# A change to a kernel

A Trainium2 kernel in raw Bass. Each change is traced through the code before it is run; then its result is given, and at the end why.

## The inputs

From the reference program:

~~~python
D_MODEL = 1024
BATCH = 1
SEQ = 1024
DEPTH = 2
GRID_W = 64
CTX_LEN = 256
F32 = jnp.float32
ALPHA = (2.0 * DEPTH) ** 0.25
BETA = (8.0 * DEPTH) ** -0.25
LN_EPS = 1e-5
NORM_EPS = 1e-6
NEG = -1e30
GLA_HEADS = 4
GLA_DK = 64
GLA_DV = 128
GLA_RANK = 16
GLA_TAU = 16.0
GLA_CHUNK = 64
NA_HEADS = 8
NA_DH = 64
NA_KH = 8
NA_KW = 16
ML_HEADS = 4
ML_DQK = 64
ML_DV = 128
ML_CHUNK = 64
SW_HEADS = 8
SW_KV_HEADS = 2
SW_DH = 64
SW_WINDOW = 128
SW_BLOCK = 128
ROPE_BASE = 10000.0
GLA_W = GLA_HEADS * GLA_DV
NA_W = NA_HEADS * NA_DH
ML_W = ML_HEADS * ML_DV
SW_W = SW_HEADS * SW_DH
EVEN_SPLITS = (GLA_HEADS * GLA_DK, GLA_HEADS * GLA_DK, GLA_W, GLA_W, 2 * GLA_RANK, NA_W, NA_W, NA_W, NA_W)
ODD_SPLITS = (ML_HEADS * ML_DQK, ML_HEADS * ML_DQK, ML_W, ML_W, 4 * ML_HEADS, SW_W, SW_KV_HEADS * SW_DH, SW_KV_HEADS * SW_DH, SW_W)
EVEN_IN = sum(EVEN_SPLITS)
ODD_IN = sum(ODD_SPLITS)
EVEN_OUT = GLA_W + NA_W
ODD_OUT = ML_W + SW_W
N_EVEN = (DEPTH + 1) // 2
N_ODD = DEPTH // 2
def setup_inputs(seed: int = 0) -> dict:
    key = jax.random.key(seed)
    ks = jax.random.split(key, 20)
    def nrm(k, shape, scale):
        return jax.random.normal(k, shape, F32) * scale
    ml_base = jnp.stack([jnp.full((ML_HEADS,), -1.0, F32), jnp.linspace(3.0, 6.0, ML_HEADS, dtype=F32)])
    return {
        'x': nrm(ks[0], (BATCH, SEQ, D_MODEL), 1.0),
        'c': nrm(ks[1], (BATCH, D_MODEL), 1.0),
        'ctx': nrm(ks[2], (BATCH, CTX_LEN, D_MODEL), 1.0),
        'c_ctx': nrm(ks[3], (D_MODEL,), 1.0),
        'w_ada': nrm(ks[4], (DEPTH, D_MODEL, 3 * D_MODEL), 0.5 * D_MODEL ** -0.5),
        'b_ada': nrm(ks[5], (DEPTH, 3 * D_MODEL), 0.02),
        'ln_g': 1.0 + nrm(ks[6], (DEPTH, D_MODEL), 0.02),
        'ln_b': nrm(ks[7], (DEPTH, D_MODEL), 0.02),
        'w_in_even': nrm(ks[8], (N_EVEN, D_MODEL, EVEN_IN), D_MODEL ** -0.5),
        'w_out_even': nrm(ks[9], (N_EVEN, EVEN_OUT, D_MODEL), BETA * EVEN_OUT ** -0.5),
        'gla_gate_w': nrm(ks[10], (N_EVEN, 2, GLA_RANK, GLA_HEADS * GLA_DK), GLA_RANK ** -0.5),
        'gla_gate_b': 2.0 + nrm(ks[11], (N_EVEN, 2, GLA_HEADS * GLA_DK), 0.1),
        'gla_norm_g': 1.0 + nrm(ks[12], (N_EVEN, GLA_W), 0.02),
        'na_rpb': nrm(ks[13], (N_EVEN, NA_HEADS, 2 * NA_KH - 1, 2 * NA_KW - 1), 0.1),
        'w_in_odd': nrm(ks[14], (N_ODD, D_MODEL, ODD_IN), D_MODEL ** -0.5),
        'w_out_odd': nrm(ks[15], (N_ODD, ODD_OUT, D_MODEL), BETA * ODD_OUT ** -0.5),
        'ml_gate_b': ml_base[None, None] + nrm(ks[16], (N_ODD, 2, 2, ML_HEADS), 0.1),
        'ml_norm_g': 1.0 + nrm(ks[17], (N_ODD, ML_W), 0.02),
        'sw_sink': nrm(ks[18], (N_ODD, SW_HEADS), 0.5),
    }
def setup_inputs(seed=0):
    import zlib
    import numpy as np
    out = dict(_drawn_inputs(seed))
    spreads = {}
    factors = {'ctx': 3.936,
     'c_ctx': 3.433,
     'b_ada': 6.716,
     'gla_gate_w': 4.282,
     'gla_gate_b': 8.0,
     'gla_norm_g': 38.57,
     'na_rpb': 64.0,
     'ml_norm_g': 60.042,
     'sw_sink': 64.0}
    for name, (base, spread) in spreads.items():
        noise = np.random.default_rng([zlib.crc32(name.encode()), seed]).standard_normal(out[name].shape)
        drawn = base * np.exp(spread * noise) if base else spread * noise
        out[name] = jnp.asarray(drawn.astype(out[name].dtype))
    for name, factor in factors.items():
        out[name] = (out[name] * factor).astype(out[name].dtype)
    return out
~~~

## The kernel

This version passes the check below. Parts that the changes do not touch are left out, as marked.

~~~python
from contextlib import ExitStack
import numpy as np
import concourse.bass as bass
from concourse import mybir
ALU = mybir.AluOpType
ACT = mybir.ActivationFunctionType
AX_X = mybir.AxisListType.X
F32 = mybir.dt.float32
P = 128
D = 1024
KT = D // P
LAT = 1024
CTX = 256
T = CTX + LAT
NT = T // P
CT = CTX // P
DEPTH = 2
ALPHA = (2.0 * DEPTH) ** 0.25
LN_EPS = 1e-5
RMS_EPS = 1e-6
GLA_TAU = 16.0
CHUNK = 64
GRID_W = 64
ROWS = LAT // GRID_W
DH = 64
QSCALE = DH ** -0.5
NEG = -1e30
LOWEST = -3.0e38
FULL_BIAS = 14 * GRID_W
MID_BIAS = 9 * GRID_W
BIAS = FULL_BIAS + MID_BIAS
VW = 129
GATE_ROWS = 64
WBUFS = 5
CHUNKS_ALL = [(0, CTX), (CTX, 512), (CTX + 512, 512)]
CHUNKS_LAT = CHUNKS_ALL[1:]
CONST = {}
# ... lines 38 to 42 left out
CONST_W = _off
SEL_AT = 2 * LAT
TABLES_W = SEL_AT + 12 * P
COLS = {}
# ... lines 47 to 51 left out
COLS_W = _off
def units_even(j):
    out = []
    for t in range(2, NT):
        r = 2 * (t - CT)
        rs = min(max(r - 4, 0), ROWS - 8)
        middle = r >= 4 and r + 1 <= ROWS - 4 and rs == r - 4
        n = (9 if middle else 8) * GRID_W
        off = FULL_BIAS if middle else (rs - r + 7 - 1) * GRID_W
        for hh in range(2):
            out.append((hh, t, CTX + rs * GRID_W, n, off))
    for t in range(CT):
        for hh in range(2):
            out.append((hh, t, 0, 0, 0))
    return out
def units_odd(j):
    out = []
    for t in range(2, NT):
        lo, hi = max(t - 1, 2), min(t + 2, NT)
        for hh in range(2):
            out.append((hh, t, lo * P, (hi - lo) * P, (lo - (t - 1)) * P))
    return out
def scan_order(d):
    if d == 0:
        return list(range(NT))
    return list(range(CT - 1, -1, -1)) + list(range(NT - 1, CT - 1, -1))
class Slot:
    pass
def interleave(main, filler):
    out, done, other = [], 0, 0
    def under_way():
        return 0 < done < len(filler) and filler[done][0] == "mm" and filler[done][7] > 0
    for i, s in enumerate(main):
        if s[0] == "lin_turn" and under_way():
            while other and under_way():
                out.append(filler[done])
                done += 1
            other += under_way()
        out.append(s)
        while done < (i + 1) * len(filler) // len(main):
            out.append(filler[done])
            done += 1
            other = other if under_way() else 0
    return out
def project(kind, dest, chunks):
    out = []
    for t0, n in chunks:
        bank, stage = Slot(), Slot()
        out += [("mm", kind, dest, t0, n, bank, stage, part) for part in range(4)]
        if dest in ("v0", "v1", "v", "vv"):
            out.append(("vturn", kind, dest, t0, n, Slot(), stage))
        if dest in ("rq", "kk") and t0 >= CTX:
            out.append(("rope", kind, dest, t0, n, Slot(), stage))
    return out
def attention(l, j, units):
    main, n = [], len(units)
    def scores(i):
        return [(kind, ("att", l, j, i), units[i]) for kind in ("scores", "softmax")] if i < n else []
    main += scores(0) + scores(1)
    for i, unit in enumerate(units):
        uid = ("att", l, j, i)
        main += [("ptrans", uid, unit)] + scores(i + 2) + [("pv", uid, unit)]
        if unit[0] == 1:
            main.append(("yout", uid, unit))
    return main
def scan(l, p):
    steps = [dict(l=l, p=p, i=i, t=(scan_order(0)[i], scan_order(1)[i]), wanted=(l == 0 or i >= CT))
             for i in range(NT)]
    for q in steps:
        q["second"] = q["t"][0] in scan_order(1)[:q["i"]]
        assert q["second"] == (q["t"][1] in scan_order(0)[:q["i"]])
    main = []
    for x in range(NT + 2):
        now, one, two = (steps[y] if 0 <= y < NT else None for y in (x, x - 1, x - 2))
        if now and l == 0:
            main.append(("lin_gate", now))
        if one:
            main.append(("lin_scale", one))
        if two:
            main += [("lin_inside", two), ("lin_chunk", two, 0), ("lin_chunk", two, 1), ("lin_out", two)]
        if now and l == 0:
            main.append(("lin_log", now))
        if one:
            main += [("lin_mul", one), ("lin_attend", one)]
        if two and two["second"] and two["wanted"]:
            main += [("lin_norm", two), ("lin_turn", two, Slot())]
    return main
def ada(l, tiles):
    return [("ada", l, f, Slot()) for f in tiles]
def qkv(group, j, chunks_q=CHUNKS_ALL):
    out = []
    for w in (("q", "k", "v") if group == "na" else ("q", "k", "v0", "v1")):
        out += project((group, j, w), w, chunks_q if w == "q" else CHUNKS_ALL)
    return out
def make_schedule():
    s = [("setup",)] + ada(0, range(16)) + [("modulate",)]
    s += project(("lr",), "lr", CHUNKS_ALL) + qkv("gla", 0)
    s += interleave(scan(0, 0), qkv("gla", 1) + ada(0, range(16, 24)))
    s += interleave(scan(0, 1), qkv("na", 0) + ada(1, range(24)))
    for j in range(4):
        if j < 3:
            fill = qkv("na", j + 1)
        else:
            fill = project(("gate", 0, 0), "gate", CHUNKS_ALL) + project(("gate", 0, 1), "gate", CHUNKS_ALL)
        s += interleave(attention(0, j, units_even(j)), fill)
    for f in range(2, 8):
        s += project(("gate", 0, f), "gate", CHUNKS_ALL)
    for f in range(8):
        s += project(("out", 0, f), "out", CHUNKS_ALL)
    s += [("norm", 0, c) for c in range(3)]
    s += project(("gates",), "gates", CHUNKS_ALL)
    s += [("rows",)]
    s += qkv("ml", 0, CHUNKS_LAT)
    s += [("rows_turn", t, Slot()) for t in range(NT)]
    s += interleave(scan(1, 0), qkv("ml", 1, CHUNKS_LAT))
    fill = project(("sw", 0, "k"), "kk", CHUNKS_ALL) + project(("sw", 0, "v"), "vv", CHUNKS_ALL)
    s += interleave(scan(1, 1), fill + project(("sw", 0, "q"), "rq", CHUNKS_LAT))
    for j in range(4):
        fill = project(("sw", j + 1, "q"), "rq", CHUNKS_LAT) if j < 3 else []
        s += interleave(attention(1, j, units_odd(j)), fill + project(("gate", 1, j), "gate", CHUNKS_LAT))
    for f in range(4, 8):
        s += project(("gate", 1, f), "gate", CHUNKS_LAT)
    for f in range(8):
        s += project(("out", 1, f), "out", CHUNKS_LAT)
    s += [("norm", 1, c) for c in range(1, 3)]
    banks, stages, out = {}, {}, []
    for st in s:
        st = list(st)
        at = {"mm": 5, "vturn": 5, "rope": 5, "ada": 3, "lin_turn": 2, "rows_turn": 2}.get(st[0])
        if at is not None:
            st[at] = banks.setdefault(st[at], len(banks))
        if st[0] in ("mm", "vturn", "rope"):
            staged = st[2] in ("v0", "v1", "v", "vv", "gate") or (st[2] in ("rq", "kk") and st[3] >= CTX)
            st[6] = stages.setdefault(st[6], len(stages)) if staged else None
        out.append(tuple(st))
    return out
SCHEDULE = make_schedule()
PLAN = []
# ... lines 190 to 193 left out
WEIGHT_AT = {k: n for n, k in enumerate(PLAN)}
RESID = [s for s in SCHEDULE if s[0] == "mm" and s[2] == "out" and s[7] == 0]
RESID_AT = {(s[1][1], s[1][2], s[3]): i for i, s in enumerate(RESID)}
STAGED = {s[6]: s for s in SCHEDULE if s[0] == "mm" and s[7] == 0 and s[6] is not None}
N_UNITS = (20, 16)
def pair_slot(kind):
    order = [("gla", 0), ("gla", 1), ("na", 0), ("na", 1), ("na", 2), ("na", 3), ("ml", 0), ("ml", 1),
             ("sw", 0), ("sw", 1), ("sw", 2), ("sw", 3)]
    n = order.index(kind[:2])
    return n % 2, (order[n - 2] if n >= 2 else None)
def readers(pair):
    if pair[0] in ("gla", "ml"):
        return [("lin_pe", pair[0] == "ml", pair[1]), ("lin_dve", pair[0] == "ml", pair[1])]
    return [("att_pe", int(pair[0] == "sw"), pair[1])]
def key_chunks(unit):
    hh, t, k0, nk, _o = unit
    full = [(o, P, (k0 + o) // P) for o in range(0, nk - nk % P, P)]
    ctx = [(nk + o, P, o // P) for o in range(0, CTX, P)]
    part = [(nk - nk % P, nk % P, (k0 + nk - nk % P) // P)] if nk % P else []
    return full + ctx + part
def before(uid, n=1):
    _, l, j, i = uid
    i += j * N_UNITS[l] - n
    return None if i < 0 else ("att", l, i // N_UNITS[l], i % N_UNITS[l])
def unit_of(uid):
    return (units_even if uid[1] == 0 else units_odd)(uid[2])[uid[3]]
class Counts:
    def __init__(self, known, sems):
        self.known, self.sems, self.now, self.new = known, sems, {}, {}
    def up(self, name, *keys, by=1):
        self.now[name] = self.now.get(name, 0) + by
        for key in keys:
            assert key not in self.new, key
            self.new[key] = (name, self.now[name])
        return self.sems[name], by
    def at(self, key):
        name, value = self.known[key] if self.known is not None else ("vector_done", 1)
        return self.sems[name], value
    def last(self, name):
        return self.sems[name], self.now[name]
SEMS = (["pool_done", "tensor_done", "vector_done", "scalar_done", "constants_loaded", "x_loaded", "tables_loaded", "spill_done",
         "out_done", "residual_loaded0", "residual_loaded1", "bias_loaded0", "bias_loaded1"]
        + [f"weight_loaded{i}" for i in range(WBUFS)])
def build(nc, a, known):
    with ExitStack() as stack:
        def sb(name, shape):
            return stack.enter_context(nc.sbuf_tensor(name, shape, F32))
        def bank(name, n=1):
            return stack.enter_context(nc.psum_tensor(name, [P, n * 512], F32))
        sems = {n: stack.enter_context(nc.semaphore(n)) for n in SEMS}
        c = Counts(known, sems)
        at, up = c.at, c.up
        hT = sb("hT", [P, KT, T])
        yT = sb("yT", [P, KT, T])
        weights = sb("weights", [P, WBUFS, KT, P])
        pair = sb("pair", [P, 2, 2 * T + NT * 2 * VW])
        kvT = sb("kvT", [P, T])
# ... lines 251 to 254 left out
        mods = sb("mods", [P, 2, 24, 2])
# ... lines 256 to 263 left out
        PJ = [bank("proj0"), bank("proj1")]
        SC = bank("scores", 2)
        TP = [bank("turned0"), bank("turned1")]
        OV = bank("values")
        MI = bank("misc")
        def const(name):
            o, n = CONST[name]
            return consts[:, o:o + n]
        def col(name, i, n=1):
            o = COLS[name][0] + i
            return cols[:, o:o + n]
        ident = const("ident")
        def pq(slot):
            return pair[:, slot, 0:T]
        def pk(slot):
            return pair[:, slot, T:2 * T]
        def pv(slot):
            return pair[:, slot, 2 * T:].rearrange("p (t h w) -> p t h w", t=NT, h=2)
        def lin_slot(l, p):
            return pair_slot(("ml" if l else "gla", p))[0]
        def att_slot(l, j):
            return pair_slot(("sw" if l else "na", j))[0]
# ... lines 286 to 288 left out
        LIN = ({"g": 0, "na": 2, "eb0": 4, "eb1": 6, "enb": 8, "ekd": 10, "kin": 12, "kd": 14, "qin": 18, "at": 22},
               {"eb0": 0, "eb1": 2, "w": 4, "qz": 8, "kd": 14, "qin": 18, "at": 22})
        def lin(l, name, n=2):
            o = LIN[l][name] * P
            return work[:, o:o + n * P]
        def decays(q):
            return lin(q["l"], f"eb{q['i'] % 2}")
        def tiles(ap):
            return ap.rearrange("p (x n) -> p x n", n=P)
# ... lines 298 to 302 left out
        def two(ap):
            return ap.rearrange("p (h n) -> p h n", h=2)
        def by_dir(ap):
            return ap.rearrange("p (d h n) -> p d h n", d=2, h=2)
        def over_heads(ap):
            return two(ap).unsqueeze(2).broadcast_to([P, 2, 2, P])
        def y_block(p, t):
            return yT[:, 2 * p:2 * p + 2, t * P:(t + 1) * P]
        def chunk_no(t0):
            return [x[0] for x in CHUNKS_ALL].index(t0)
        def sum_bank(t0):
            return [SC[:, 0:512], SC[:, 512:1024], TP[0][:, :]][chunk_no(t0)]
        def square_bank(ci):
            return [MI, OV, TP[1]][ci]
        def step_before(q, first=0):
            l, p, i = q["l"], q["p"], q["i"]
            if i > first:
                return l, p, i - 1
            return (l, 0, NT - 1) if p else None
        def first_wanted(l):
            return CT if l else 0
        def out_bank(l, d):
            if l:
                return (OV[:, 0:2 * VW], SC[:, 512:512 + 2 * VW])[d]
            return OV[:, d * 2 * P:(d + 1) * 2 * P]
        block = stack.enter_context(nc.Block())
        @block.sync
        def _(sp):
            for name, dst in (("consts", consts), ("cols", cols), ("gate_w", gate_w)):
                sp.dma_start(dst[:, :], a[name]).then_inc(*up("constants_loaded", ("loaded", name), by=16))
            sent = [0, 0]
            def load_weights(upto):
                while sent[0] < min(upto, len(PLAN)):
                    n = sent[0]
                    if n >= WBUFS:
                        sp.wait_ge(*at(("weight_used", n - WBUFS)))
                    sp.dma_start(weights[:, n % WBUFS, :, :], a["weights"][n]).then_inc(
                        *up(f"weight_loaded{n % WBUFS}", ("weight", n), by=16))
                    sent[0] += 1
            def load_bias(j, hh):
                if j >= 1:
                    sp.wait_ge(*at(("softmax_dve", ("att", 0, j - 1, 14 + hh))))
                sp.dma_start(tables[:, hh * BIAS:(hh + 1) * BIAS], a["bias"][2 * j + hh]).then_inc(
                    *up(f"bias_loaded{hh}", ("bias", j, hh), by=16))
            load_weights(2)
            for k in range(KT):
                sp.dma_start(hT[:, k, :], a["xT"][k]).then_inc(*up("x_loaded", ("x", k), by=16))
            for s in SCHEDULE:
                if s[0] == "ada":
                    load_weights(WEIGHT_AT[("ada", s[1], s[2])] + WBUFS)
                if s[0] == "mm" and s[7] == 0:
                    if s[2] == "out":
                        l, f, t0, n, i = s[1][1], s[1][2], s[3], s[4], sent[1]
                        if i >= 2:
                            sp.wait_ge(*at(("resid_used", i - 2)))
                        if f == 0 and t0 == (CTX if l else 0):
                            sp.wait_ge(*at(("att_pe", l, 3)))
                            sp.wait_ge(*at(("y_turned_pe", l, 3)))
                            if l:
                                sp.wait_ge(*at(("spill", 2)))
                        src = a["x1T"] if l else a["xT"]
                        sp.dma_start(x_stage[i % 2][:, 0:n], src[f, :, t0:t0 + n]).then_inc(
                            *up(f"residual_loaded{i % 2}", ("resid", i), by=16))
                        sent[1] += 1
# ... lines 367 to 371 left out
                if s[0] == "norm":
                    l, ci = s[1], s[2]
                    t0, n = CHUNKS_ALL[ci]
                    if l == 0 and ci == 0:
                        sp.wait_ge(*at(("softmax_dve", ("att", 0, 3, 15))))
                        sp.dma_start(tables[:, :], a["tables"]).then_inc(*up("tables_loaded", ("tables",), by=16))
                    sp.wait_ge(*at(("normed", l, ci)))
                    dst, lo = (a["out"], t0 - CTX) if l else (a["x1T"], t0)
                    sp.dma_start(dst[:, :, lo:lo + n].rearrange("k p n -> p k n"), yT[:, :, t0:t0 + n]).then_inc(
                        *(up("out_done", ("stored", ci), by=16) if l else up("spill_done", ("spill", ci), by=16)))
            sp.wait_ge(*at(("spill", 2)))
            sp.wait_ge(*at(("stored", 2)))
        @block.tensor
        def _(pe):
            def done(ins, *keys):
                ins.then_inc(*up("tensor_done", *keys))
            def s_setup():
                pe.wait_ge(*at(("cond",)))
            def s_ada(l, f, u):
                n = WEIGHT_AT[("ada", l, f)]
                pe.wait_ge(*at(("weight", n)))
                if u >= 2:
                    pe.wait_ge(*at(("proj_free", u - 2)))
                for k in range(KT):
                    last = nc.tensor.matmul(PJ[u % 2][:, 0:2], weights[:, n % WBUFS, k, :], col("cond", 2 * k, 2),
                                            start=(k == 0), stop=(k == KT - 1))
                done(last, ("proj", u), ("weight_used", n))
            def column_sum(l, f, t0, n):
                pe.wait_ge(*at(("resid_sum", l, f, t0)))
                last = nc.tensor.matmul(sum_bank(t0)[:, 0:n], const("ones"), hT[:, f, t0:t0 + n],
                                        start=(f == 0), stop=(f == KT - 1), skip_group_check=True)
                if f == KT - 1:
                    done(last, ("sum", l, t0))
            def s_mm(kind, dest, t0, n, u, stage, part):
                w = WEIGHT_AT[kind]
                src = yT if dest == "out" else hT
                if part == 0:
                    pe.wait_ge(*at(("weight", w)))
                    pe.wait_ge(*at(("proj_free", u - 2)))
                    if dest == "lr":
                        pe.wait_ge(*at(("modulated",)))
                    if dest == "gates":
                        pe.wait_ge(*at(("h1", chunk_no(t0))))
                    if dest == "out" and kind[2] == 0:
                        for f in range(KT):
                            pe.wait_ge(*at(("gated", kind[1], f, t0)))
                for k in range(2 * part, 2 * part + 2):
                    last = nc.tensor.matmul(PJ[u % 2][:, 0:n], weights[:, w % WBUFS, k, :], src[:, k, t0:t0 + n],
                                            start=(k == 0), stop=(k == KT - 1))
                if part == 3:
                    done(last, ("proj", u), *([("weight_used", w)] if t0 + n == T else []))
                    if dest == "out":
                        f, l = kind[2], kind[1]
                        if f >= 1:
                            column_sum(l, f - 1, t0, n)
                        if f == KT - 1 and t0 + n == T:
                            for t1, n1 in (CHUNKS_LAT if l else CHUNKS_ALL):
                                column_sum(l, KT - 1, t1, n1)
            def s_norm(l, ci):
                t0, n = CHUNKS_ALL[ci]
                for f in range(KT):
                    pe.wait_ge(*at(("square", l, ci, f)))
                    last = nc.tensor.matmul(square_bank(ci)[:, 0:n], const("ones"), sq_stage[f % 2][:, 0:n],
                                            start=(f == 0), stop=(f == KT - 1))
                    done(last, ("square_used", l, ci, f))
            def s_vturn(kind, dest, t0, n, u, stage):
                pe.wait_ge(*at(("staged", stage)))
                pe.wait_ge(*at(("proj_free", u - 2)))
                for i in range(n // P):
                    last = nc.tensor.transpose(PJ[u % 2][:, i * P:(i + 1) * P],
                                               vstage[:, stage % 2, i * P:(i + 1) * P], ident)
                done(last, ("proj", u), ("stage_used", stage))
            def s_rope(kind, dest, t0, n, u, stage):
                pe.wait_ge(*at(("staged", stage)))
                pe.wait_ge(*at(("proj_free", u - 2)))
                done(nc.tensor.matmul(PJ[u % 2][:, 0:n], const("perm"), vstage[:, stage % 2, 0:n], start=True,
                                      stop=True), ("proj", u))
            def s_scores(uid, unit):
                _, l, j, i = uid
                hh, t, k0, nk, _o = unit
                if i == 0:
                    for w in (("rq",) if l else ("q", "k", "v")):
                        pe.wait_ge(*at(("filled", "sw" if l else "na", j, w)))
                    if l:
                        pe.wait_ge(*at(("filled", "sw", 0, "kk")))
# ... lines 457 to 469 left out
                done(nc.tensor.matmul(SC[:, co:co + CTX], q, keys[lo:hi, 0:CTX], start=True, stop=True,
                                      skip_group_check=True), ("scores", uid))
            def s_ptrans(uid, unit):
                pe.wait_ge(*at(("softmax_act", uid)))
                if before(uid):
# ... lines 475 to 480 left out
                for x, (o, w, _t) in enumerate(chunks):
                    last = nc.tensor.transpose(TP[x // 4][0:w, (x % 4) * P:(x % 4 + 1) * P],
                                               prob[uid[3] % 2][:, o:o + w], ident)
                    if x % 4 == 3 or x == len(chunks) - 1:
                        done(last, ("turned", uid, x // 4), *([("turned", uid)] if x == len(chunks) - 1 else []))
            def s_pv(uid, unit):
                _, l, j, i = uid
                hh = unit[0]
# ... lines 489 to 498 left out
                done(last, ("pv", uid), *([("att_pe", l, j)] if i == N_UNITS[l] - 1 else []))
            def s_yout(uid, unit):
                _, l, j, i = uid
                pe.wait_ge(*at(("att_out", uid)))
                if before(uid, 2):
                    pe.wait_ge(*at(("y_copied", before(uid, 2))))
                done(nc.tensor.transpose(MI[:, 0:P], ytok, ident), ("ytok_used", uid),
                     *([("y_turned_pe", l, j)] if i == N_UNITS[l] - 1 else []))
# ... lines 507 to 519 left out
            def s_lin_scale(q):
                l, p, i = q["l"], q["p"], q["i"]
                if i == 0:
                    for w in ("q", "k", "v0", "v1"):
                        pe.wait_ge(*at(("filled", "ml" if l else "gla", p, w)))
                    if l:
                        pe.wait_ge(*at(("rows_turned", NT - 1)))
# ... lines 527 to 583 left out
                        last = nc.tensor.matmul(out_bank(l, d)[:, h * vw:(h + 1) * vw], lin(l, "at", 4)[:, o:o + P],
                                                pv(lin_slot(l, p))[:, q["t"][d], h, 0:vw],
                                                start=(h == 0 and (l == 1 or d == 0)), stop=False,
                                                skip_group_check=True)
# ... lines 588 to 619 left out
            def s_lin_turn(q, u):
                l, p, i = q["l"], q["p"], q["i"]
                pe.wait_ge(*at(("lin_y", l, p, i)))
                pe.wait_ge(*at(("proj_free", u - 2)))
                first = 0 if q["t"][0] < q["t"][1] else 1
                for h in range(2):
                    for x in range(2):
                        d = first if x == 0 else 1 - first
                        last = nc.tensor.transpose(PJ[u % 2][:, (2 * h + x) * P:(2 * h + x + 1) * P],
                                                   osum[:, (2 * d + h) * P:(2 * d + h + 1) * P], ident)
                done(last, ("proj", u), ("osum_used", l, p, i))
            def s_rows_turn(t, u):
                if t == 0:
                    pe.wait_ge(*at(("rows_act",)))
                    pe.wait_ge(*at(("rows_dve",)))
                pe.wait_ge(*at(("proj_free", u - 2)))
                for i, k in enumerate((0, 6, 7)):
                    last = nc.tensor.transpose(PJ[u % 2][:, i * GATE_ROWS:(i + 1) * GATE_ROWS],
                                               yT[0:GATE_ROWS, k, t * P:(t + 1) * P],
                                               ident[0:GATE_ROWS, 0:GATE_ROWS])
                done(last, ("proj", u))
# ... lines 641 to 648 left out
        def _(dve):
            V = nc.vector
            def link(ins, *keys):
                ins.then_inc(*up("vector_done", *keys))
                dve.wait_ge(*c.last("vector_done"))
            def s_setup():
                link(V.memset(kvT[:, :], 1.0), ("lr_ones",))
                for slot in range(2):
                    link(V.memset(pv(slot)[:, :, :, P:VW], 1.0), ("v_ones", slot))
                dve.wait_ge(*at(("cond_exp",)))
                cond = col("cond", 0, 16)
                link(V.tensor_scalar(rstat[:, :], rstat[:, :], 1.0, None, ALU.add))
                link(V.reciprocal(rstat[:, :], rstat[:, :]))
                link(V.tensor_tensor(cond, cond, rstat[:, :], ALU.mult), ("cond",))
            def s_ada(l, f, u):
                dve.wait_ge(*at(("proj", u)))
                link(V.tensor_scalar(mods[:, l, f, :], PJ[u % 2][:, 0:2], col("b_ada", l * 24 + f),
                                     1.0 if 8 <= f < 16 else 0.0, ALU.add, ALU.add), ("proj_free", u), ("mods", l, f))
            def s_modulate():
                dve.wait_ge(*at(("x", KT - 1)))
                for k in range(KT):
                    for w, (t0, n) in ((1, (0, CTX)), (0, (CTX, LAT))):
                        link(V.tensor_scalar(hT[:, k, t0:t0 + n], hT[:, k, t0:t0 + n], mods[:, 0, 8 + k, w:w + 1],
                                             mods[:, 0, k, w:w + 1], ALU.mult, ALU.add),
                             *([("modulated",)] if (k, w) == (KT - 1, 0) else []))
            def s_mm(kind, dest, t0, n, u, stage, part):
                if part != 3:
                    return
                ps = PJ[u % 2][:, 0:n]
                if dest == "gate":
                    l, f = kind[1], kind[2]
                    e, y = vstage[:, stage % 2, 0:n], yT[:, f, t0:t0 + n]
                    dve.wait_ge(*at(("staged", stage)))
                    link(V.tensor_scalar(e, e, 1.0, None, ALU.add))
                    link(V.reciprocal(e, e))
                    link(V.tensor_tensor(e, ps, e, ALU.mult), ("proj_free", u))
                    dve.wait_ge(*at(("y_turned", l, f)))
                    link(V.tensor_tensor(y, y, e, ALU.mult), ("gated", l, f, t0), ("stage_used", stage))
                elif dest == "out":
                    l, f = kind[1], kind[2]
                    i = RESID_AT[(l, f, t0)]
                    dve.wait_ge(*at(("proj", u)))
                    dve.wait_ge(*at(("resid_scaled", i)))
                    w = 1 if t0 == 0 else 0
                    link(V.scalar_tensor_tensor(out=hT[:, f, t0:t0 + n], in0=ps, scalar=mods[:, l, 16 + f, w:w + 1],
                                                in1=x_stage[i % 2][:, 0:n], op0=ALU.mult, op1=ALU.add),
                         ("proj_free", u), ("resid_sum", l, f, t0), ("resid_used", i))
# ... lines 696 to 711 left out
            def s_rope(kind, dest, t0, n, u, stage):
# ... lines 713 to 727 left out
                link(V.tensor_tensor(dst, dst, st, ALU.add), ("stage_used", stage), *([key] if t0 + n == T else []))
            def s_softmax(uid, unit):
                _, l, j, i = uid
                hh, t, k0, nk, bo = unit
                st = stat[:, i % 4, :]
                dve.wait_ge(*at(("scores", uid)))
                if before(uid, 2):
                    dve.wait_ge(*at(("turned", before(uid, 2))))
# ... lines 736 to 746 left out
                link(V.tensor_scalar(st[:, 2:3], st[:, 1:2], st[:, 0:1] if nk else LOWEST, -1.0, ALU.max, ALU.mult),
                     ("softmax_dve", uid))
            def s_ptrans(uid, unit):
                chunks = key_chunks(unit)
                if len(chunks) <= 4:
                    return
                dve.wait_ge(*at(("turned", uid, 1)))
                if before(uid, 2):
                    dve.wait_ge(*at(("pv", before(uid, 2))))
                pt = prob_t[uid[3] % 2]
                whole = [x for x in chunks[4:] if x[1] == P]
# ... lines 758 to 760 left out
                if half:
                    w = chunks[-1][1]
                    link(V.tensor_copy(pt[0:w, 512 + n:512 + n + P], TP[1][0:w, n:n + P]), ("pt", uid, 1))
            def s_pv(uid, unit):
                _, l, j, i = uid
                hh = unit[0]
# ... lines 767 to 770 left out
                link(V.reciprocal(st[:, 6:7], st[:, 4:5]))
                dve.wait_ge(*at(("pv", uid)))
                if hh == 0 and before(uid):
                    dve.wait_ge(*at(("ytok_used", before(uid))))
                link(V.tensor_scalar(ytok[:, hh * DH:(hh + 1) * DH], OV[:, 0:DH], st[:, 6:7], None, ALU.mult),
                     ("att_out", uid))
            def s_lin_log(q):
                p, i = q["p"], q["i"]
                dve.wait_ge(*at(("gate_log", p, i)))
                if step_before(q):
                    dve.wait_ge(*at(("scale", *step_before(q))))
                link(V.scalar_tensor_tensor(out=lin(0, "g"), in0=SC[:, 0:2 * P], scalar=0.0, in1=lin(0, "na"),
                                            op0=ALU.min, op1=ALU.subtract), ("g", 0, p, i))
# ... lines 784 to 838 left out
                link(V.tensor_tensor(by_dir(lin(l, "at", 4)), by_dir(TP[0][:, 0:4 * P]), other, ALU.mult),
                     ("attend_done", l, p, i))
            def s_lin_chunk(q, n):
                l, p, i = q["l"], q["p"], q["i"]
                if i == NT - 1 and n == 1:
                    return
                vw = VW if l else P
                dve.wait_ge(*at(("update", l, p, i, n)))
                for d in range(2):
                    half = n if d == 0 else 1 - n
                    o = d * P + half * CHUNK + (CHUNK - 1 if d == 0 else 0)
                    link(V.scalar_tensor_tensor(out=state[d][:, 0:vw], in0=state[d][:, 0:vw],
                                                scalar=decays(q)[:, o:o + 1], in1=TP[1][:, d * vw:(d + 1) * vw],
                                                op0=ALU.mult, op1=ALU.add), ("state", l, p, i, n, d))
# ... lines 853 to 892 left out
            def second_steps(l):
                return [1] * (l == 0) + list(range(CT + (NT - CT) // 2, NT))
            def s_lin_norm(q):
                l, p, i = q["l"], q["p"], q["i"]
                dve.wait_ge(*at(("rms", l, p, i)))
                scale = rstat[:, 4:8].unsqueeze(2).broadcast_to([P, 4, P])
                link(V.tensor_tensor(tiles(osum), tiles(osum), scale, ALU.mult), ("lin_y", l, p, i))
            def s_rows():
                dve.wait_ge(*at(("gates_filled",)))
                R = [yT[0:GATE_ROWS, k, :] for k in range(KT)]
                C = [x.rearrange("p (c n) -> p c n", n=CHUNK) for x in R]
# ... lines 904 to 906 left out
                link(V.scalar_tensor_tensor(out=R[1], in0=R[1], scalar=0.0, in1=R[2], op0=ALU.min, op1=ALU.subtract))
                def running(src, dst, op, by):
                    f, b = slice(0, 32), slice(32, 64)
                    link(V.tensor_tensor(C[dst][f, :, by:], C[src][f, :, by:], C[src][f, :, :CHUNK - by], op))
                    link(V.tensor_copy(C[dst][f, :, :by], C[src][f, :, :by]))
                    link(V.tensor_tensor(C[dst][b, :, :CHUNK - by], C[src][b, :, :CHUNK - by], C[src][b, :, by:], op))
                    link(V.tensor_copy(C[dst][b, :, CHUNK - by:], C[src][b, :, CHUNK - by:]))
# ... lines 914 to 938 left out
                link(V.tensor_tensor(R[7], u, R[1], ALU.subtract), ("rows_dve",))
            def s_norm(l, ci):
                t0, n = CHUNKS_ALL[ci]
                dve.wait_ge(*at(("sum", l, t0)))
# ... lines 943 to 968 left out
        def _(act):
            def link(ins, *keys):
                ins.then_inc(*up("scalar_done", *keys))
                act.wait_ge(*c.last("scalar_done"))
            def run(out, in_, func, keys=(), **kw):
                link(nc.scalar.activation(out, in_, func, **kw), *keys)
            def s_setup():
                nc.scalar.preload_act_table_set("natural_log_exp_and_others")
                act.wait_ge(*at(("loaded", "gate_w")))
                run(rstat[:, :], col("cond", 0, 16), ACT.Exp, [("cond_exp",)], scale=-1.0)
            def s_mm(kind, dest, t0, n, u, stage, part):
                if part != 3:
                    return
                ps = PJ[u % 2][:, 0:n]
                if dest == "out":
                    i = RESID_AT[(kind[1], kind[2], t0)]
                    act.wait_ge(*at(("resid", i)))
                    run(x_stage[i % 2][:, 0:n], x_stage[i % 2][:, 0:n], ACT.Copy, [("resid_scaled", i)], scale=ALPHA)
                    return
                act.wait_ge(*at(("proj", u)))
                if stage is not None:
                    if stage >= 2:
                        act.wait_ge(*at(("stage_used", stage - 2)))
                    st = vstage[:, stage % 2, 0:n]
                    if dest == "gate":
                        run(st, ps, ACT.Exp, [("staged", stage)], scale=-1.0)
                    else:
                        run(st, ps, ACT.Copy, [("staged", stage), ("proj_free", u)],
                            scale=QSCALE if dest == "rq" else 1.0)
                elif dest == "lr":
                    act.wait_ge(*at(("lr_ones",)))
                    run(kvT[0:16, t0:t0 + n], PJ[u % 2][0:16, 0:n], ACT.Copy)
                    run(kvT[32:48, t0:t0 + n], PJ[u % 2][32:48, 0:n], ACT.Copy,
                        [("proj_free", u)] + ([("filled_lr",)] if t0 + n == T else []))
                elif dest == "gates":
                    act.wait_ge(*at(("spill", 2)))
                    for k in range(2):
                        r = slice(k * GATE_ROWS, (k + 1) * GATE_ROWS)
                        run(yT[0:GATE_ROWS, k, t0:t0 + n], PJ[u % 2][r, 0:n], ACT.Identity,
                            ([("proj_free", u)] + ([("gates_filled",)] if t0 + n == T else [])) if k else [],
                            bias=cols[r, COLS["gate_b"][0]:COLS["gate_b"][0] + 1])
                elif dest == "kk":
                    act.wait_ge(*at(("lin_pe", False, 1)))
                    run(kvT[:, t0:t0 + n], ps, ACT.Copy, [("proj_free", u)])
                else:
                    slot, prev = pair_slot(kind)
                    for r in readers(prev) if prev and t0 in (0, CTX) else []:
                        act.wait_ge(*at(r))
                    dst = (pq if dest == "q" else pk)(slot)[:, t0:t0 + n]
                    scaled = dest == ("k" if kind[0] == "ml" else "q")
                    run(dst, ps, ACT.Copy, [("proj_free", u)] + ([("filled", *kind)] if t0 + n == T else []),
                        scale=QSCALE if scaled else 1.0)
            def s_vturn(kind, dest, t0, n, u, stage):
                if kind[:2] != ("ml", 0):
                    return
                slot, prev = pair_slot(kind)
                act.wait_ge(*at(("proj", u)))
                for r in readers(prev) if t0 == 0 else []:
                    act.wait_ge(*at(r))
                nt, t = n // P, t0 // P
                run(pv(slot)[:, t:t + nt, 1 if dest == "v1" else 0, 0:P],
                    PJ[u % 2][:, 0:n].rearrange("p (t n) -> p t n", n=P), ACT.Copy,
                    [("proj_free", u)] + ([("filled", *kind)] if t0 + n == T else []))
            def s_softmax(uid, unit):
                _, l, j, i = uid
                hh, nk = unit[0], unit[3]
                st, pr = stat[:, i % 4, :], prob[i % 2][:, 0:nk + CTX]
                act.wait_ge(*at(("softmax_dve", uid)))
                if l:
                    run(st[:, 5:6], col("sink", j + 4 * hh), ACT.Exp, bias=st[:, 2:3])
                run(pr, pr, ACT.Exp, [("softmax_act", uid)], bias=st[:, 2:3], accum_out=st[:, 4:5])
            def s_ptrans(uid, unit):
                act.wait_ge(*at(("turned", uid, 0)))
                if before(uid, 2):
                    act.wait_ge(*at(("pv", before(uid, 2))))
                n = min(len(key_chunks(unit)), 4) * P
                run(prob_t[uid[3] % 2][:, 0:n], TP[0][:, 0:n], ACT.Copy, [("pt", uid, 0)])
            def s_yout(uid, unit):
                _, l, j, i = uid
                t = unit[1]
                act.wait_ge(*at(("ytok_used", uid)))
                run(yT[:, 4 + j, t * P:(t + 1) * P], MI[:, 0:P], ACT.Copy,
                    [("y_copied", uid)] + ([("y_turned", l, 4 + j)] if i == N_UNITS[l] - 1 else []))
            def s_lin_gate(q):
                p, i, na = q["p"], q["i"], lin(0, "na")
                act.wait_ge(*at(("gate", p, i, 1)))
                if step_before(q):
                    act.wait_ge(*at(("g", *step_before(q))))
                run(na, SC[:, 0:2 * P], ACT.Abs)
                run(na, na, ACT.Exp, scale=-1.0)
                run(na, na, ACT.Ln, [("gate_log", p, i)], bias=col("one", 0))
# ... lines 1060 to 1082 left out
            def s_lin_out(q):
                if not (q["second"] and q["wanted"]):
                    return
                l, p, i = q["l"], q["p"], q["i"]
                act.wait_ge(*at(("lin_read", l, p, i)))
                for x in range(4):
                    run(lin(l, "at", 1), osum[:, x * P:(x + 1) * P], ACT.Square, accum_out=rstat[:, x:x + 1])
                run(rstat[:, 0:4], rstat[:, 0:4], ACT.Ln, scale=1.0 / P, bias=col("eps", 1))
                run(rstat[:, 4:8], rstat[:, 0:4], ACT.Exp, [("rms", l, p, i)], scale=-0.5)
            def s_lin_turn(q, u):
# ... lines 1093 to 1095 left out
                for h in range(2):
                    f = 2 * p + h
                    keys = []
                    if h:
                        keys = [("proj_free", u)]
                        if i == NT - 1:
                            keys += [("y_turned", l, 2 * p), ("y_turned", l, 2 * p + 1), ("lin_act", l, p)]
                    run(yT[:, f, :].rearrange("p (t n) -> p t n", n=P)[:, lo:hi + 1:hi - lo, :],
                        two(PJ[u % 2][:, 2 * h * P:2 * (h + 1) * P]), ACT.Copy, keys, scale=col("norm_g", l * 4 + f))
            def s_rows():
                R = [yT[0:GATE_ROWS, k, :] for k in range(KT)]
                act.wait_ge(*at(("rows_abs",)))
                run(R[2], R[2], ACT.Exp)
                run(R[2], R[2], ACT.Ln, [("rows_log",)], bias=cols[0:GATE_ROWS, COLS["one"][0]:COLS["one"][0] + 1])
                act.wait_ge(*at(("rows_dve",)))
                run(rows2[:, 1, :], rows2[:, 1, :], ACT.Exp)
                run(R[6], R[6], ACT.Exp)
                run(R[7], R[7], ACT.Exp, [("rows_act",)])
            def s_rows_turn(t, u):
                act.wait_ge(*at(("proj", u)))
                src = PJ[u % 2][:, 0:3 * GATE_ROWS].rearrange("p (i g r) -> p i g r", i=3, g=2)[:, :, :, 0:4]
                for i in range(3):
                    run(tokc[:, t, i, :].rearrange("p (g r) -> p g r", g=2), src[:, i, :, :], ACT.Copy,
                        [("proj_free", u), ("rows_turned", t)] if i == 2 else [])
            def s_norm(l, ci):
                t0, n = CHUNKS_ALL[ci]
                for f in range(KT):
                    act.wait_ge(*at(("centred", l, ci, f)))
                    if f >= 2:
                        act.wait_ge(*at(("square_used", l, ci, f - 2)))
                    run(sq_stage[f % 2][:, 0:n], hT[:, f, t0:t0 + n], ACT.Square, [("square", l, ci, f)])
                act.wait_ge(*at(("square_used", l, ci, KT - 1)))
                run(rstd[:, 0:n], square_bank(ci)[:, 0:n], ACT.Ln, scale=1.0 / D, bias=col("eps", 0))
                run(rstd[:, 0:n], rstd[:, 0:n], ACT.Exp, [("rstd", l, ci)], scale=-0.5)
                for f in range(KT):
                    act.wait_ge(*at(("scaled", l, ci, f)))
                    run(yT[:, f, t0:t0 + n], hT[:, f, t0:t0 + n], ACT.Identity,
                        [("x_after", l, ci, f)] + ([("normed", l, ci)] if f == KT - 1 else []),
                        scale=col("ln_g", l * 8 + f), bias=col("ln_b", l * 8 + f))
            part = {"setup": s_setup, "mm": s_mm, "vturn": s_vturn, "softmax": s_softmax, "ptrans": s_ptrans, "yout": s_yout,
                    "lin_gate": s_lin_gate, "lin_scale": s_lin_scale, "lin_out": s_lin_out, "lin_turn": s_lin_turn,
                    "rows": s_rows, "rows_turn": s_rows_turn, "norm": s_norm}
            for s in SCHEDULE:
                if s[0] in part:
                    part[s[0]](*s[1:])
        @block.gpsimd
        def _(pool):
            def s_lin_mul(q):
                l, p, i = q["l"], q["p"], q["i"]
                if l == 0 or not q["wanted"]:
                    return
                pool.wait_ge(*at(("q_zero", p)))
                pool.wait_ge(*at(("filled", "ml", p, "q")))
                if i > CT:
# ... lines 1150 to 1208 left out
    def spread(src, starts, width):
        out = np.zeros((D, P), np.float32)
        for to, fr in starts:
            out[:, to:to + width] = src[:, fr:fr + width]
        return out
# ... lines 1214 to 1249 left out
        rows = slice(half * GRID_W, (half + 1) * GRID_W)
# ... lines 1251 to 1261 left out
    def put(name, value):
        o, n = COLS[name]
        cols[:, o:o + n] = value
# ... lines 1265 to 1282 left out
    xT = np.concatenate([w["ctx"][0], w["x"][0]]).T.reshape(KT, P, T)
    return {"consts": constants(), "cols": cols, "gate_w": gate_w, "tables": layer1_tables(),
            "bias": bias_tables(w["na_rpb"][0]), "weights": weight_tiles(w), "xT": np.ascontiguousarray(xT)}
def declare(nc, arrays):
    a = {n: nc.dram_tensor(f"in_{n}", v.shape, F32, kind="ExternalInput").ap() for n, v in arrays.items()}
    a["x1T"] = nc.dram_tensor("x1T", (KT, P, T), F32, kind="Internal").ap()
    a["out"] = nc.dram_tensor("out_0", (KT, P, LAT), F32, kind="ExternalOutput").ap()
    return a
def kernel(**inputs):
    from concourse.bacc import Bacc
    from concourse.bass_utils import run_bass_kernel_spmd
    arrays = layouts({k: np.asarray(v) for k, v in inputs.items()})
    counted = None
    for _ in range(2):
        nc = Bacc("TRN2", target_bir_lowering=False, num_devices=1)
        counted = build(nc, declare(nc, arrays), counted)
    r = run_bass_kernel_spmd(nc, [{f"in_{n}": np.ascontiguousarray(v) for n, v in arrays.items()}], core_ids=[0])
    out = r.results[0]["out_0"]
    return np.ascontiguousarray(out.reshape(D, LAT).T).reshape(1, LAT, D)
~~~

## The check

Each version is built for the chip and then run in the instruction-level simulator with its race detector on. The run must end, and the outputs must be finite and agree with the reference within bounds. A version can fail by a data race, a semaphore race, a deadlock, NaN or inf, wrong values, a read of memory that it has not written, or a refusal by the build. The simulator fills memory that was never written with NaN and refuses most reads of bytes that still belong to an earlier tile.

## Change 1, to the kernel above

~~~diff
--- before.py
+++ after.py
@@ -108,11 +108,14 @@
     def scores(i):
         return [(kind, ("att", l, j, i), units[i]) for kind in ("scores", "softmax")] if i < n else []
     main += scores(0) + scores(1)
-    for i, unit in enumerate(units):
-        uid = ("att", l, j, i)
-        main += [("ptrans", uid, unit)] + scores(i + 2) + [("pv", uid, unit)]
-        if unit[0] == 1:
-            main.append(("yout", uid, unit))
+    for i in range(n + 2):
+        if i < n:
+            main.append(("ptrans", ("att", l, j, i), units[i]))
+        main += scores(i + 2)
+        if 0 <= i - 1 < n:
+            main.append(("pv", ("att", l, j, i - 1), units[i - 1]))
+        if 0 <= i - 2 < n and units[i - 2][0] == 1:
+            main.append(("yout", ("att", l, j, i - 2), units[i - 2]))
     return main
 def scan(l, p):
     steps = [dict(l=l, p=p, i=i, t=(scan_order(0)[i], scan_order(1)[i]), wanted=(l == 0 or i >= CT))
@@ -144,13 +147,15 @@
         out += project((group, j, w), w, chunks_q if w == "q" else CHUNKS_ALL)
     return out
 def make_schedule():
-    s = [("setup",)] + ada(0, range(16)) + [("modulate",)]
+    s = [("setup",)]
+    for k in range(KT):
+        s += ada(0, (k, 8 + k)) + [("modulate", k)]
     s += project(("lr",), "lr", CHUNKS_ALL) + qkv("gla", 0)
-    s += interleave(scan(0, 0), qkv("gla", 1) + ada(0, range(16, 24)))
-    s += interleave(scan(0, 1), qkv("na", 0) + ada(1, range(24)))
+    s += interleave(scan(0, 0), qkv("gla", 1))
+    s += interleave(scan(0, 1), qkv("na", 0) + ada(0, range(16, 24)))
     for j in range(4):
         if j < 3:
-            fill = qkv("na", j + 1)
+            fill = qkv("na", j + 1) + ada(1, range(8 * j, 8 * j + 8))
         else:
             fill = project(("gate", 0, 0), "gate", CHUNKS_ALL) + project(("gate", 0, 1), "gate", CHUNKS_ALL)
         s += interleave(attention(0, j, units_even(j)), fill)
@@ -162,6 +167,7 @@
     s += project(("gates",), "gates", CHUNKS_ALL)
     s += [("rows",)]
     s += qkv("ml", 0, CHUNKS_LAT)
+    s += [("rows_exp",)]
     s += [("rows_turn", t, Slot()) for t in range(NT)]
     s += interleave(scan(1, 0), qkv("ml", 1, CHUNKS_LAT))
     fill = project(("sw", 0, "k"), "kk", CHUNKS_ALL) + project(("sw", 0, "v"), "vv", CHUNKS_ALL)
@@ -231,9 +237,9 @@
         return self.sems[name], value
     def last(self, name):
         return self.sems[name], self.now[name]
-SEMS = (["pool_done", "tensor_done", "vector_done", "scalar_done", "constants_loaded", "x_loaded", "tables_loaded", "spill_done",
+SEMS = (["pool_done", "tensor_done", "vector_done", "scalar_done", "constants_loaded", "tables_loaded", "spill_done",
          "out_done", "residual_loaded0", "residual_loaded1", "bias_loaded0", "bias_loaded1"]
-        + [f"weight_loaded{i}" for i in range(WBUFS)])
+        + [f"x_loaded{k}" for k in range(KT)] + [f"weight_loaded{i}" for i in range(WBUFS)])
 def build(nc, a, known):
     with ExitStack() as stack:
         def sb(name, shape):
@@ -346,7 +352,7 @@
                     *up(f"bias_loaded{hh}", ("bias", j, hh), by=16))
             load_weights(2)
             for k in range(KT):
-                sp.dma_start(hT[:, k, :], a["xT"][k]).then_inc(*up("x_loaded", ("x", k), by=16))
+                sp.dma_start(hT[:, k, :], a["xT"][k]).then_inc(*up(f"x_loaded{k}", ("x", k), by=16))
             for s in SCHEDULE:
                 if s[0] == "ada":
                     load_weights(WEIGHT_AT[("ada", s[1], s[2])] + WBUFS)
@@ -408,14 +414,14 @@
                 if part == 0:
                     pe.wait_ge(*at(("weight", w)))
                     pe.wait_ge(*at(("proj_free", u - 2)))
-                    if dest == "lr":
-                        pe.wait_ge(*at(("modulated",)))
                     if dest == "gates":
                         pe.wait_ge(*at(("h1", chunk_no(t0))))
                     if dest == "out" and kind[2] == 0:
                         for f in range(KT):
                             pe.wait_ge(*at(("gated", kind[1], f, t0)))
                 for k in range(2 * part, 2 * part + 2):
+                    if dest == "lr" and t0 == 0:
+                        pe.wait_ge(*at(("modulated", k)))
                     last = nc.tensor.matmul(PJ[u % 2][:, 0:n], weights[:, w % WBUFS, k, :], src[:, k, t0:t0 + n],
                                             start=(k == 0), stop=(k == KT - 1))
                 if part == 3:
@@ -664,13 +670,12 @@
                 dve.wait_ge(*at(("proj", u)))
                 link(V.tensor_scalar(mods[:, l, f, :], PJ[u % 2][:, 0:2], col("b_ada", l * 24 + f),
                                      1.0 if 8 <= f < 16 else 0.0, ALU.add, ALU.add), ("proj_free", u), ("mods", l, f))
-            def s_modulate():
-                dve.wait_ge(*at(("x", KT - 1)))
-                for k in range(KT):
-                    for w, (t0, n) in ((1, (0, CTX)), (0, (CTX, LAT))):
-                        link(V.tensor_scalar(hT[:, k, t0:t0 + n], hT[:, k, t0:t0 + n], mods[:, 0, 8 + k, w:w + 1],
-                                             mods[:, 0, k, w:w + 1], ALU.mult, ALU.add),
-                             *([("modulated",)] if (k, w) == (KT - 1, 0) else []))
+            def s_modulate(k):
+                dve.wait_ge(*at(("x", k)))
+                for w, (t0, n) in ((1, (0, CTX)), (0, (CTX, LAT))):
+                    link(V.tensor_scalar(hT[:, k, t0:t0 + n], hT[:, k, t0:t0 + n], mods[:, 0, 8 + k, w:w + 1],
+                                         mods[:, 0, k, w:w + 1], ALU.mult, ALU.add),
+                         *([] if w else [("modulated", k)]))
             def s_mm(kind, dest, t0, n, u, stage, part):
                 if part != 3:
                     return
@@ -1107,6 +1112,8 @@
                 act.wait_ge(*at(("rows_abs",)))
                 run(R[2], R[2], ACT.Exp)
                 run(R[2], R[2], ACT.Ln, [("rows_log",)], bias=cols[0:GATE_ROWS, COLS["one"][0]:COLS["one"][0] + 1])
+            def s_rows_exp():
+                R = [yT[0:GATE_ROWS, k, :] for k in range(KT)]
                 act.wait_ge(*at(("rows_dve",)))
                 run(rows2[:, 1, :], rows2[:, 1, :], ACT.Exp)
                 run(R[6], R[6], ACT.Exp)
@@ -1134,7 +1141,7 @@
                         scale=col("ln_g", l * 8 + f), bias=col("ln_b", l * 8 + f))
             part = {"setup": s_setup, "mm": s_mm, "vturn": s_vturn, "softmax": s_softmax, "ptrans": s_ptrans, "yout": s_yout,
                     "lin_gate": s_lin_gate, "lin_scale": s_lin_scale, "lin_out": s_lin_out, "lin_turn": s_lin_turn,
-                    "rows": s_rows, "rows_turn": s_rows_turn, "norm": s_norm}
+                    "rows": s_rows, "rows_exp": s_rows_exp, "rows_turn": s_rows_turn, "norm": s_norm}
             for s in SCHEDULE:
                 if s[0] in part:
                     part[s[0]](*s[1:])
~~~

### Trace

1. The hunks, in order.
   - `attention`: iteration x now emits ptrans(x), scores/softmax(x+2), pv(x-1), yout(x-2). It touches TP, SC, OV, MI, `prob`, `prob_t`, `stat` and `ytok`.
   - `make_schedule`: ada pairs (k, 8+k) are each followed by `("modulate", k)`. Later ada tiles move to other fillers, touching PJ banks, weight slots and `mods`. `("rows_exp",)` is added after `qkv("ml", 0)`.
   - SEMS and the sync queue: `x_loaded` becomes `x_loaded0..7`.
   - PE `s_mm`: waits on `("modulated", k)` per k for lr at t0 == 0.
   - DVE `s_modulate(k)`: modulates one hT tile per call.
   - ACT: `s_rows` is split, and the new step is added to `part`.

2. Attention indices. With n = 20:
   - x=0: ptrans 0, scores 2.
   - x=1: ptrans 1, scores 3, pv 0.
   - x=2: ptrans 2, scores 4, pv 1. Unit 0 has hh 0, so there is no yout.
   - x=3: ptrans 3, scores 5, pv 2, yout 1.
   - x=19: ptrans 19, pv 18, yout 17.
   - x=20: pv 19.
   - x=21: yout 19.

   `scores(i)` returns an empty list for i >= n. Every unit gets one pv, and every odd unit gets one yout. For n = 16 the last two trips give pv 15 and yout 15. The keys `att_pe` and `y_turned_pe` are still raised once per pair.

3. Is `prob_t` overwritten before the delayed pv reads it? ACT ptrans(x) has `act.wait_ge(*at(("pv", before(uid, 2))))`, and DVE ptrans has the same wait. Two buffers hold units x and x-1. pv(x-2) was issued at trip x-1, ahead of ptrans(x). For x=5, slot 1 waits for pv(3), issued at trip 4. This holds without a cycle.

4. Does `prob` survive? softmax(x+2) on DVE waits on `("turned", before(uid, 2))`, which is turned(x). PE ptrans(x) raises it and stands before scores(x+2). pv reads `prob_t` rather than `prob`, so the extra lag does not touch it.

5. `stat` has four slots. At trip x, DVE softmax(x+2) writes slot (x+2)%4 before DVE pv(x-1) reads slot (x-1)%4. At x=5 these are slots 3 and 0. The next writer of slot 0 is softmax(8) at trip 6, after DVE pv(4) at trip 5, and every DVE operation is linked by a semaphore wait. ACT's accumulator write follows `softmax_dve`, so it too is behind that read. At a head change, 20 and 16 are both multiples of 4, so the rotation continues. The lag of one fits; the slot would be lost only at a larger lag.

6. `ytok`: does DVE pv(2) overwrite it before yout(1), now that PE issues pv(2) first? DVE has `if hh == 0 and before(uid): dve.wait_ge(*at(("ytok_used", before(uid))))`, so pv(2) waits for yout(1). PE at trip 3 issues pv(2), then yout(1), which waits for att_out(1), raised by DVE at trip 2. PE pv(2) does not need att_out(2). No cycle appears, and pv(3) writes its half only after pv(2) on DVE. For head j+1, unit 0 waits for unit 19's yout, issued at trip 21 of the previous head.

7. MI: yout waits on `y_copied` two units back, so yout(3) waits for the ACT copy of yout(1). ACT yout(1) is at trip 3, and PE yout(3) at trip 5. Closed.

8. OV: PE pv(x) must follow the DVE read for pv(x-1). Formerly, for even x, yout(x-1) stood between them on PE and waited for att_out(x-1); now it comes after pv(x). The waits of PE `s_pv` are in the left-out lines. A guard there on the previous unit's att_out would be satisfiable, since DVE pv(x-1) is a trip earlier. The same holds for the TP guard in `s_ptrans`: pt(x-1) comes from ACT and DVE ptrans(x-1), which need only pv(x-3). The guards themselves cannot be read here.

9. First modulation. Trip k=0 runs ada 0, ada 8, modulate 0; trip k=3 runs ada 3, ada 11, modulate 3; k=7 ends with ada 7, ada 15, modulate 7. DVE writes `mods[:, 0, k]` and `mods[:, 0, 8 + k]` before reading them, linked. `dve.wait_ge(*at(("x", k)))` now has its own semaphore, value 16, with one DMA on each. That also avoids the hazard the Trainium skill's DMA page names, where increments of several DMAs in flight mix on one semaphore. There are 12 + 8 + 5 = 25 semaphores, against the 256 on the core, of which some are reserved.

10. Is a modulated tile read early? The w=1 write, [0, 256), comes first, and the w=0 write, [256, 1280), carries the key. lr at t0=0 is the first projection; its parts 0 to 3 cover k = 0,1; 2,3; 4,5; 6,7, each with a wait before the matmul. Later chunks and projections follow on the same PE queue, after all eight waits. The accumulation group stays open across these waits in one PJ bank, and no other matmul enters it.

11. Moved ada tiles. ada(0, 16..23) lies in scan(0,1)'s filler, before `("out", 0, f)` reads `mods[:, 0, 16 + f]`. ada(1, ...) gives 0-7, 8-15 and 16-23 for j = 0, 1, 2, all before the layer-0 norm. PJ numbers are assigned in schedule order; each ada waits for `proj_free(u-2)` and is freed by DVE in its own step. In `interleave`, `under_way` tests `[0] == "mm"` before index 7, so a short ada tuple is safe. An ada is atomic and never sits between parts of one mm.

12. Weights: at ada n the sync queue loads up to n+5, so it waits for weight_used(n-1) at most, which is earlier in the schedule. The slot semaphore is reused only after weight_used(n-5). PLAN's construction and the call site of `load_bias` are left out. `load_bias` itself waits for softmax_dve of units 14 and 15 of the previous head, whose relative place has not moved.

13. `rows_exp`: ACT `s_rows` keeps the wait on rows_abs and raises rows_log. `R` is redefined in the new function, and `"rows_exp"` is in ACT's `part`. It waits for rows_dve, the last printed key of DVE `s_rows`. rows_act is needed by PE at rows_turn t=0, one step later. Between them, `qkv("ml", 0)` writes `pair` and `vstage` and leaves yT rows 2, 6 and 7 alone. Its vturns are evacuated by ACT, not by the busy DVE, and need no rows key. The delayed exponentials therefore still act on the same bytes.

14. Layer ends: residual DMAs wait for att_pe and y_turned_pe of pair 3. The last yout is the final attention step on PE, and `gated` waits for y_turned. sum and square banks are reused after those.

15. Weighing. No printed line yields a race or a cycle. The riskiest new access is the `ytok`/OV pair: DVE pv of an even unit against the later yout. For `ytok`, the `ytok_used` wait closes it; for OV, the guard is in unseen lines. The four-slot `stat` and the `pv` wait two units back accommodate the added lag. The forecast is a pass, with the remaining doubt on those PE guards.

Verdict before the run: it passes the check (chance of passing: 83 in 100).

### Result

The version passed the check.

## Why change 1 passed

A near version failed with a semaphore race:

~~~text
SemaphoreRace: DVE (I-7948) waits for semaphore $105 x_loaded >= 16, which can be met by SP (I-57) (incremented it to 16) and also by SP (I-64) (incremented it to 128): on hardware the wait may pass after either.
~~~

From that version to this one:

~~~diff
--- before.py
+++ after.py
@@ -238,7 +238,7 @@
     def last(self, name):
         return self.sems[name], self.now[name]
-SEMS = (["pool_done", "tensor_done", "vector_done", "scalar_done", "constants_loaded", "x_loaded", "tables_loaded", "spill_done",
+SEMS = (["pool_done", "tensor_done", "vector_done", "scalar_done", "constants_loaded", "tables_loaded", "spill_done",
          "out_done", "residual_loaded0", "residual_loaded1", "bias_loaded0", "bias_loaded1"]
-        + [f"weight_loaded{i}" for i in range(WBUFS)])
+        + [f"x_loaded{k}" for k in range(KT)] + [f"weight_loaded{i}" for i in range(WBUFS)])
 def build(nc, a, known):
     with ExitStack() as stack:
@@ -353,5 +353,5 @@
             load_weights(2)
             for k in range(KT):
-                sp.dma_start(hT[:, k, :], a["xT"][k]).then_inc(*up("x_loaded", ("x", k), by=16))
+                sp.dma_start(hT[:, k, :], a["xT"][k]).then_inc(*up(f"x_loaded{k}", ("x", k), by=16))
             for s in SCHEDULE:
                 if s[0] == "ada":
~~~

The place most easily broken is the per-tile wait in `s_modulate(k)`. The passing kernel had one wait, `dve.wait_ge(*at(("x", KT - 1)))`. All eight loads raised `x_loaded` by 16, so that wait asked for 8 × 16 = 128, the full sum. Only all loads together can reach it.

The change waits on `("x", k)` for each tile. On a shared semaphore the first wait is `x_loaded >= 16`. The near version's message says that I-57 can meet it and so can I-64, the load that brings the count to 128. The eight DMAs are in flight together, and partial completions of later tiles can add up to 16 while tile 0 has not landed. DVE would then modulate stale bytes.

The deciding rule is in the message, and the Trainium skill's DMA page agrees: each engine's share adds its own increment, so DMAs in flight that are waited for one by one need a semaphore each.

`up(f"x_loaded{k}", ("x", k), by=16)` with the eight names in `SEMS` gives each semaphore a single DMA. A value of 16 then means exactly that tile. `("modulated", k)` carries the order on to each `lr` matmul of the first chunk. What a chip does here is not run.

The trace in hindsight. The forecast was right. Step 9 decided it: it gave each load its own semaphore with value 16, named the mixed-increment hazard, and counted 12 + 8 + 5 = 25 semaphores. Step 10 carried the order on to PE. Steps 8 and 12 left open the OV and TP guards and the unseen PLAN and `load_bias` call site; step 8 reasoned only that an OV guard on the previous unit's `att_out`, and likewise the TP guard, would be satisfiable. The pass settles these doubts for the simulator only. The final step ranked the `ytok`/OV pair as riskiest, while the near version's fault lay in the load semaphore.

To carry over. When one wait for the total of several DMAs in flight is split into a wait per DMA, check that each DMA raises its own semaphore, because an intermediate count on a shared one does not identify which load has landed.
